# A change to a kernel

A Trainium2 kernel in raw Bass. Each change is traced through the code before it is run; then its result is given, and at the end why.

## The inputs

From the reference program:

~~~python
D_MODEL = 1024
BATCH = 1
SEQ = 512
DEPTH = 2
CHUNK = 128
RET_HEADS = 4
RET_QK_DIM = 128
RET_V_DIM = 256
RET_QK_WIDTH = RET_HEADS * RET_QK_DIM
RET_V_WIDTH = RET_HEADS * RET_V_DIM
GMLP_GROUPS = 4
GMLP_WIDTH = D_MODEL
GMLP_GROUP_DIM = GMLP_WIDTH // GMLP_GROUPS
POOL_WINDOWS = (2, 4, 8, 16)
POOL_GROUPS = 4
POOL_WIDTH = D_MODEL
POOL_GROUP_DIM = POOL_WIDTH // POOL_GROUPS
N_BRANCH = 3
BRANCH_WIDTH = D_MODEL
D_FF = 4 * D_MODEL
N_MOD = 6
ROPE_BASE = 10000.0
EPS = 1e-6
SPLITS = (RET_QK_WIDTH, RET_QK_WIDTH, RET_V_WIDTH, RET_V_WIDTH,
          GMLP_WIDTH, GMLP_WIDTH, POOL_WIDTH, N_BRANCH * D_MODEL)
D_IN = 2 * RET_QK_WIDTH + 2 * RET_V_WIDTH + 2 * GMLP_WIDTH + POOL_WIDTH + N_BRANCH * D_MODEL
N_A_LAYERS = DEPTH // 2
N_B_LAYERS = DEPTH - N_A_LAYERS
A_HEADS = 16
A_HEAD_DIM = D_MODEL // A_HEADS
A_QKV_WIDTH = 3 * A_HEADS * A_HEAD_DIM
Q_BLOCK = 128
B_GROUPS = ((128, 1), (512, 4), (2048, 16))
B_N_GROUPS = len(B_GROUPS)
B_HEADS_PER_GROUP = 8
def setup_inputs(seed=0):
    out = dict(first_inputs(seed))
    for name, value in second_inputs(seed + 1).items():
        if name != "x":
            out[name + "_2"] = value
    return out
def setup_inputs(seed=0):
    import zlib
    import numpy as np
    out = dict(_drawn_inputs(seed))
    spreads = {}
    factors = {'norm1': 4.821,
     'norm2': 3.449,
     'bs_gmlp': 2.72,
     'vnorm_gmlp': 8.0,
     'b_pool': 29.19,
     'kv_norm_g_2': 3.232,
     'ffn_conv_b_2': 2.869}
    for name, (base, spread) in spreads.items():
        noise = np.random.default_rng([zlib.crc32(name.encode()), seed]).standard_normal(out[name].shape)
        drawn = base * np.exp(spread * noise) if base else spread * noise
        out[name] = __import__('jax').numpy.asarray(drawn.astype(out[name].dtype))
    for name, factor in factors.items():
        out[name] = (out[name] * factor).astype(out[name].dtype)
    return out
~~~

## The kernel

This version passes the check below. Parts that the changes do not touch are left out, as marked.

~~~python
from contextlib import ExitStack, contextmanager
import numpy as np
import concourse.bass as bass
from concourse import mybir
F32 = mybir.dt.float32
F32R = mybir.dt.float32r
I32 = mybir.dt.int32
ACT = mybir.ActivationFunctionType
ALU = mybir.AluOpType
AX = mybir.AxisListType
P = 128
S = 512
D = 1024
KT = D // P
TT = S // P
LAYERS = 2
R_HEADS, R_V = 4, 256
A_HEADS = 16
FF2 = 2816
SLABS = (8, 8, 6)
EPS = 1e-6
NEG = -1e30
RING = 4
# ... lines 24 to 26 left out
N_ADA = 6 * D // P
N_FIRST = 16
FIRST_ON_PE = (1,)
FIRST_MOD = (8, 0, None, 9, 10, 2, 11, 3, 12, 4, 13, 5, 14, 6, 15, 7)
FIRST_SHIFT = tuple(n for n, m in enumerate(FIRST_MOD) if m is None)
# ... lines 32 to 35 left out
FFN2_TILES = 2 * sum(SLABS) + 8 * len(SLABS)
TILES = LAYERS * LAYER_TILES + (16 + 8 + 8 + FFN2_TILES) + (12 + 12 + 12 + 4 + FFN2_TILES)
C_ID, C_ONES, C_FOLD, C_CAUSAL, C_EDGE = 0, P, 2 * P, 3 * P, 4 * P
# ... lines 39 to 45 stand in the diff
class Count:
    def __init__(self, start=0):
        self.n, self.off = start, None
    def value(self, back=0):
        return self.n - back if self.off is None else self.off + (self.n - back)
    def next(self, k=1):
        self.n += k
        return self.value()
# ... lines 54 to 61 left out
        for c, _, off, k in saved:
            c.off = i * k if off is None else off + i * k
        yield i
        for c, n, _, k in saved:
# ... lines 66 to 68 left out
def build(nc, stream, first, xT, cvec, pos, consts, decay, tables, vec1, ws, bs, vec2, wf, outT):
    with ExitStack() as ctx:
        def sb(name, shape, dt=F32):
            return ctx.enter_context(nc.sbuf_tensor(name, shape, dt))
        def sem(name):
            return ctx.enter_context(nc.semaphore(name))
# ... lines 75 to 88 left out
        A, B, M = act3[:, 0:KT], act3[:, KT:2 * KT], act3[:, 2 * KT:3 * KT]
        st = sb("st", [P, 4, S])
        with nc.sbuf_tensor("tabR", [P, 4, S], F32R) as tabR:
            pass
        tab = sb("tab", [P, 3072])
        with nc.sbuf_tensor("scrR", [P, 1280], F32R) as scrR:
            pass
        scr = sb("scr", [P, 1280])
        cst = sb("cst", [P, C_ALL])
        v1 = sb("v1", [P, LAYERS * V_ALL])
        v2 = sb("v2", [P, W_ALL])
# ... lines 100 to 102 left out
        cs = sb("cs", [P, 3, 8])
# ... lines 104 to 107 left out
        stat = sb("stat", [P, 16])
        pb = ctx.enter_context(nc.psum_tensor("pb", [P, 8, S], F32))
        dec = tab[:, 0:2048].rearrange("p (h s) -> p h s", h=R_HEADS)
        cosT, sinT = tab[:, 2048:2560], tab[:, 2560:3072]
        dist, tri = tab[:, 2048:3072], tab[:, 2560:3072]
        wsT = scr[:, 0:512].rearrange("p (g t) -> p g t", g=4)
        bsb = scr[:, 512:1024].rearrange("p (g t) -> p g t", g=4)
        ident, fold = cst[:, C_ID:C_ID + P], cst[:, C_FOLD:C_FOLD + 16]
        zT = tab[:, 0:S]
        rows = tab[:, S:2 * S]
# ... lines 118 to 123 stand in the diff
        sT_at = [0, 512, 896, 1152]
        Osq = [yF[:, h * 2 * S:(h + 1) * 2 * S] for h in range(2)]
        r_head = lambda h: yF[:, (4 + h % 2) * S:(5 + h % 2) * S]
# ... lines 127 to 136 left out
        edgeA = st[:, 1]
# ... lines 138 to 209 left out
        r_tok = stat[:, 8:12]
# ... lines 211 to 218 left out
        half_full = sem("half_full")
        token_full = sem("token_full")
        bank_free = sem("bank_free")
# ... lines 222 to 227 stand in the diff
        layer_done = sem("layer_done")
        c_act = sem("c_act")
        r_turned = sem("r_turned")
        c_in = sem("c_in")
        x_in = [sem(f"x_in{n}") for n in range(4)]
# ... lines 233 to 239 stand in the diff
        h_pool = sem("h_pool")
        dec_in = sem("dec_in")
        c_spread = sem("c_spread")
        c_seen = sem("c_seen")
        ws_seen = sem("ws_seen")
        ws_in = sem("ws_in")
        trig_arg = sem("trig_arg")
        trig = sem("trig")
# ... lines 248 to 253 left out
        squared = sem("squared")
        sq_sum = sem("sq_sum")
        rs_ready = sem("rs_ready")
        rs_full = sem("rs_full")
        summed = sem("summed")
        rooted = sem("rooted")
# ... lines 260 to 336 left out
        def _(sp):
            freed = Count()
            def into_ring(n):
                sp.wait_ge(lo_ready, freed.next())
                sp.dma_start(raw[:, n % RING], stream[n]).then_inc(landed[n % RING], 16)
# ... lines 342 to 351 stand in the diff
            into_ring(0)
            into_place(3, 4)
# ... lines 354 to 359 left out
            sp.dma_start(cst[:, C_FOLD:C_EDGE], consts[:, C_FOLD:C_EDGE]).then_inc(fold_in, 16)
            early = 3 * RING
            for n in range(RING, early):
                into_ring(n)
                if n == early - 4:
                    sp.dma_start(tab[:, 0:2048], decay).then_inc(dec_in, 16)
            with repeat(sp, (TILES - early) // RING, {freed: RING}) as i:
                for s in range(RING):
                    sp.wait_ge(lo_ready, freed.next())
                    sp.dma_start(raw[:, s], stream[bass.ds(i * RING + (early + s), 1)].rearrange("a p c -> (a p) c")
                                 ).then_inc(landed[s], 16)
            for half, n, size in OUTS:
                c = HALF[half]
                sp.wait_ge(out_ready, KT * half + n + size)
                sp.dma_start(outT[:, n:n + size, c], act3[:, n:n + size, c]).then_inc(out_done, 16)
            sp.wait_ge(out_done, 16 * len(OUTS))
# ... lines 376 to 382 stand in the diff
                for k in range(1, KT - 2):
                    pool.wait_ge(squared, sq.next())
                    pool.tensor_tensor(A[:, 0], A[:, 0], A[:, k], ALU.add)
                    pool.drain()
                for k, c, full in ((KT - 2, HALF[0], 1), (KT - 2, HALF[1], 0), (KT - 1, HALF[1], 1)):
                    pool.wait_ge(squared, sq.next(2 if k == KT - 2 and not full else 1))
                    pool.tensor_tensor(A[:, 0, c], A[:, 0, c], A[:, k, c], ALU.add)
# ... lines 390 to 392 left out
            def sum_last():
                pool.wait_ge(squared, sq.next())
                for k in range(1, KT - 3):
                    pool.wait_ge(squared, sq.next())
                    pool.tensor_tensor(A[:, 0], A[:, 0], A[:, k], ALU.add)
                    pool.drain()
                for half, c in enumerate(HALF):
                    for k in (KT - 3,) if half else (KT - 3, KT - 2):
                        pool.wait_ge(squared, sq.next(2 if half else 1))
# ... lines 402 to 404 left out
            def sum_all(double=False, split=False):
                for k in range(KT):
                    pool.wait_ge(squared, sq.next(2 if double else 1))
# ... lines 408 to 412 left out
                if split:
                    pool.sem_inc(late_added, 1)
                    pool.wait_ge(late_rounded, lr.next())
                    pool.tensor_tensor(sumL, A[:, 0], sumH.bitcast(F32), ALU.subtract)
                    pool.drain()
                pool.sem_inc(sq_sum, 1)
            sq.next(KT)
            for k in range(POOL_RESTS):
                if k < RING:
                    pool.wait_ge(hi_ready, k + 1)
                    pool.tensor_tensor(lo[:, k], raw[:, k], hi[:, k].bitcast(F32), ALU.subtract)
                    pool.drain().then_inc(lo_ready, 1)
# ... lines 425 to 430 stand in the diff
                pool.dma_start(scr[:, 512:1024], bs[span(l, 1)].to_broadcast([P, 512])).then_inc(ws_in, 16)
                pool.wait_ge(ws_in, vecs.next(32))
                pool.sem_inc(ws_seen, 1)
# ... lines 434 to 450 left out
            pool.wait_ge(layer_done, 1 + LAYERS)
# ... lines 452 to 470 left out
            pool.wait_ge(y_ready, 56 * LAYERS + 8)
# ... lines 472 to 491 left out
            for p in range(B_PAIRS):
                if p >= 2:
                    pool.wait_ge(b_total, p - 1)
                for u in (1, 2):
                    for hp in range(2):
                        pool.wait_ge(bT_exp, 2 * (4 * p + u) + hp + 1)
                        total = summed_B(p, hp)
                        if u == 1:
                            first, second = (yF[:, (2 * n + hp) * S:(2 * n + hp + 1) * S] for n in range(2))
# ... lines 501 to 514 left out
        def _(pe):
# ... lines 516 to 519 left out
            on, ss, rs, squares, rounded = Count(1), Count(), Count(), Count(), Count()
            pe.sem_inc(tile_done, 4)
            pe.sem_inc(o_full, 1)
# ... lines 523 to 568 left out
            def spread_c():
                for k in range(KT):
                    ins = pe.matmul(pb[:, 6 + k // 4, k % 4 * P:(k % 4 + 1) * P], cs[:, 1, k:k + 1].to_broadcast([P, P]),
                                    ident, start=True, stop=True)
# ... lines 573 to 579 left out
            def tiles_N(groups, aH, aL, ada=False):
                with repeat(pe, groups, {tiles: RING + 4 * ada, banks: RING}):
                    for s in range(RING):
                        pe.wait_ge(lo_ready, tiles.next(5 if ada and s == 3 else 1))
                        for t in range(TT):
# ... lines 585 to 592 left out
                            if s == RING - 1 and t < TT - 1:
                                ins.then_inc(token_full, 1)
                        ins.then_inc(tile_done, 1)
# ... lines 596 to 606 stand in the diff
                for j in range(KT):
# ... lines 608 to 632 stand in the diff
                        pe.matmul(pb[:, s], w_of[:, s, k * P:(k + 1) * P], a[:, k],
                                  start=k == 0 and w_of is hi and a is hH, stop=False)
                def rounded_in(k):
# ... lines 636 to 641 left out
                keep_busy(4, RING)
# ... lines 643 to 734 left out
            def half_sums(half):
                pe.wait_ge(sq_sum, ss.next())
                pe.wait_ge(squared, squares.next(2 if half else KT))
# ... lines 738 to 741 left out
                ins.then_inc(summed, 1)
            def half_spread(half):
                pe.wait_ge(rs_ready, rs.next())
# ... lines 745 to 748 left out
                ins.then_inc(rs_full, 1)
# ... lines 750 to 757 left out
            def final_mean(half):
                pe.wait_ge(sq_sum, ss.next())
                for k in (0, KT - 2, KT - 1) if half else (0, KT - 1):
                    if k:
                        pe.wait_ge(squared, squares.next((2 if k == KT - 2 else 1) if half else KT))
                    ins = pe.matmul(pb[:, 4 + half, HALF[0]], meanF.to_broadcast([P, P]), A[:, k, HALF[half]],
                                    start=k == 0, stop=k == KT - 1)
                ins.then_inc(summed, 1)
# ... lines 766 to 800 left out
            def late_sums():
                pe.wait_ge(sq_sum, ss.next())
                squares.next(8)
                column_of(0, A[:, 0], True, True).then_inc(summed, 1)
# ... lines 805 to 808 left out
            def second_of_two():
                column_of(1, B[:, 0], False, True).then_inc(summed, 1)
            def late_mean():
                pe.wait_ge(sq_sum, ss.next())
                squares.next(8)
                pe.matmul(pb[:, 5], meanR[:].to_broadcast([P, P]), sumH, start=True, stop=False)
                pe.matmul(pb[:, 5], meanR[:].to_broadcast([P, P]), sumL, start=False, stop=True).then_inc(summed, 1)
            def late_spread(double=False):
                pe.wait_ge(rs_ready, rs.next())
                for n, r in enumerate((r_tok, r_first)[0:1 + double]):
                    for t in range(TT):
                        ins = pe.matmul(pb[:, 5 + n, t * P:(t + 1) * P], r[:, t:t + 1].to_broadcast([P, P]), ident,
                                        start=True, stop=True)
                ins.then_inc(rs_full, 1)
            def gated_pairs(ada=False):
                with repeat(pe, 4, {tiles: RING + 4 * ada, banks: RING}):
                    for s in range(RING):
                        if s % 2:
# ... lines 827 to 832 stand in the diff
            first_norm()
            for l in range(LAYERS):
# ... lines 835 to 843 left out
                v_tok = act3[:, KT:2 * KT].rearrange("p (j a) s -> p j (a s)", j=TT)
# ... lines 845 to 864 left out
                def square_sum(h):
# ... lines 866 to 869 left out
                    pe.matmul(pb[:, mean_bank(h)], onesR[:].to_broadcast([P, P]), sqL(h), start=False, stop=True
                              ).then_inc(summed, 1)
# ... lines 872 to 1073 left out
            def values_A(p):
                last = p == A_HEADS // 2 - 1
# ... lines 1076 to 1244 left out
        def _(act):
# ... lines 1246 to 1249 left out
            act.sem_inc(bank_free, 4)
# ... lines 1251 to 1267 left out
            def to_st(s, scale=1.0, bias=0.0, func=ACT.Identity, bank=None):
                act.wait_ge(st_free, stf.next())
                b = s if bank is None else bank
                act.activation(st[:, s:s + 1], pb[:, b:b + 1], func, bias=bias, scale=scale).then_inc(bank_free, 1)
            def tiles_T(n, drain, uses_st=True, last=False, peel=False, ada=False, x_steps={}):
# ... lines 1273 to 1302 left out
            sums = Count()
            def square(k):
                act.activation(act3[:, at(k)], x[:, at(k)], ACT.Square).then_inc(squared, 1)
            def root(a=0, b=4):
                act.wait_ge(summed, sums.next())
                act.activation(stat[:, 8 + a:8 + b], pb[:, 4, a:b], ACT.Sqrt, bias=epsc, scale=1.0 / D).then_inc(rooted, 1)
            xa, hs = Count(), Count()
            def to_x_halved(shift, peel=False):
                def square_of(k, c):
                    act.wait_ge(x_added, xa.next())
                    act.activation(A[:, k, c], x[:, k, c], ACT.Square).then_inc(squared, 1)
                def rounded(half, k):
                    c = HALF[half]
                    act.wait_ge(h_scaled, hs.next())
                    act.activation(hH[:, k, c], st[:, k % 4, c], ACT.Identity, bias=shift[:, k:k + 1]).then_inc(h_rounded, 1)
# ... lines 1318 to 1341 left out
            def to_late(dst, gain, double=False, second=None):
                def work(k):
                    act.wait_ge(x_added, xa.next())
                    act.activation(dst[:, k], x[:, k], ACT.Identity, bias=0.0, scale=gain[:, k:k + 1]).then_inc(h_rounded, 1)
                    square(k)
                    if double:
                        act.activation(B[:, k], x[:, k], ACT.Square, scale=v2[:, W_FIN1 + k:W_FIN1 + k + 1]).then_inc(squared, 1)
# ... lines 1349 to 1352 left out
            la = Count()
            def wide_rows():
                tick(0)
                act.wait_ge(late_added, la.next())
                act.activation(sumH, A[:, 0], ACT.Copy).then_inc(late_rounded, 1)
                act.wait_ge(summed, sums.next())
                act.activation(rows, pb[:, 5], ACT.Abs_reciprocal_sqrt, bias=epsc, scale=-2.0)
                act.drain()
                act.activation(root_sq, rows, ACT.Square).then_inc(rooted, 1)
            def late_tiles(work, func=ACT.Sqrt):
                act.activation(cs[:, 2, 0:1], epsc, func)
                tick(0)
                for n in range(KT):
                    done.next()
# ... lines 1367 to 1373 stand in the diff
                if double:
                    act.wait_ge(second_mean, 1)
                    act.activation(r_tok, stat2[:, 4:8], ACT.Sqrt).then_inc(rooted, 1)
                act.wait_ge(rs_full, spreads.next())
                act.activation(rows, pb[:, 5], ACT.Copy).then_inc(r_copied, 1)
            def round_h(shift=None, tick_at=None):
                for k in range(KT):
                    if k == tick_at:
                        tick(0)
# ... lines 1383 to 1388 stand in the diff
                if k % 2 == 0:
# ... lines 1390 to 1399 stand in the diff
                act.activation(hi[:, s], raw[:, s], ACT.Copy).then_inc(hi_ready, 1)
            first_hi(0)
            for k in range(KT):
                act.wait_ge(xr_ready, k + 1)
                act.wait_ge(mod_ready, k + 1)
                scale, shift = geff[:, k:k + 1], mod[:, k:k + 1]
                act.activation(hH[:, k], A[:, k], ACT.Identity, bias=shift, scale=scale).then_inc(h_rounded, 1)
# ... lines 1407 to 1409 left out
                    act.wait_ge(h_pool, k - 3)
                act.activation(st[:, k % 4], A[:, k], ACT.Identity, bias=shift, scale=scale)
# ... lines 1412 to 1421 stand in the diff
                tiles_T(16, drain, ada=ada)
            of, means, oa = Count(1), Count(), Count()
            for l in range(LAYERS):
                def drain_to(first, func):
                    def drain(i, s):
                        act.activation(act3[:, at(i * RING + s + first), :], pb[:, s:s + 1], func
                                       ).then_inc(bank_free, 1)
                    return drain
                def drain_tok(first, func):
                    def drain(i, t):
                        act.activation(act3[:, bass.ds(i + first + 2 * t, 1), :], pb[:, t:t + 1], func
                                       ).then_inc(bank_free, 1)
# ... lines 1434 to 1443 left out
                def root_of(h):
                    act.wait_ge(summed, sums.next())
# ... lines 1446 to 1449 left out
                    act.activation(rr_head(h), r_head(h), ACT.Square).then_inc(rooted, 1)
# ... lines 1451 to 1470 left out
                act.activation(stat[:, 8:12], stat[:, 12:16], ACT.Sqrt).then_inc(rooted, 1)
                tiles_T(8, drain_to(0, ACT.Gelu_apprx_tanh), uses_st=False, ada=True)
                for n in range(KT):
# ... lines 1474 to 1477 left out
                    act.activation(A[:, n], pb[:, s], ACT.Copy).then_inc(bank_free, 1)
# ... lines 1479 to 1498 left out
            def conv_ffn(layer):
                wide_rows()
                first = 0
                for j, n in enumerate(SLABS):
                    def gate(m):
                        s = 2 * m % RING + 1
                        act.wait_ge(conv_done, cv.next())
                        act.activation(A[:, s], A[:, s], ACT.Silu).then_inc(gated, 1)
                    if j:
                        tick(0)
                    for i in range(2 * n):
# ... lines 1510 to 1519 left out
                        act.activation(A[:, s], st[:, s], ACT.Identity, scale=w, bias=b).then_inc(c_ready, 1)
                        if i % 2 == 0 and m:
                            act.wait_ge(product, pr.next())
                            act.activation(midH[:, m - 1], A[:, 2 * (m - 1) % RING], ACT.Copy).then_inc(product_hi, 1)
# ... lines 1524 to 1529 left out
            def split_hi(first):
                for n in range(8):
# ... lines 1532 to 1536 left out
                    act.activation(halved[:, first + n], st[:, s], ACT.Copy).then_inc(qk_hi, 1)
# ... lines 1538 to 1545 left out
            act.activation(lf[:, 3], lf[:, 2], ACT.Ln, bias=1.0).then_inc(e_ready, 1)
            split_hi(8)
            act.activation(cs[:, 2, 0:1], epsc, ACT.Exp)
            for g in range(2):
                for s in range(RING):
                    tick(s)
                if g:
                    act.wait_ge(max_full, 1)
                    for a in (0, 64):
                        act.activation(mRow[a:a + 16], pb[0:16, 7], ACT.Copy, scale=-1.0).then_inc(max_row, 1)
# ... lines 1556 to 1564 left out
            def exps_A(p):
                for n, (j, hp) in enumerate(A_BLOCKS):
# ... lines 1567 to 1570 left out
                    act.activation(probsA(p, hp, j), pb[:, a_bank(p, hp, j), a_col(j):a_col(j) + S - j * P], ACT.Exp,
                                   bias=negc[:, h:h + 1]).then_inc(sT_exp, 1)
# ... lines 1573 to 1593 left out
            def max_rows():
                act.wait_ge(b_max, 1)
                for a in (0, 64):
                    act.activation(cRow[a:a + 8], pb[0:8, 6], ACT.Copy, scale=-1.0).then_inc(b_max_row, 1)
                    act.activation(mRow[a:a + 8].rearrange("p (r b) -> p r b", r=4), by_residue(pb[0:8, 6]), ACT.Copy,
                                   scale=-1.0).then_inc(b_max_row, 1)
# ... lines 1600 to 1664 left out
            def final_square(k, c):
                act.wait_ge(x_added, xa.next())
                act.activation(A[:, k, c], x[:, k, c], ACT.Square).then_inc(squared, 1)
            def final_root(half):
                c = HALF[half]
                act.wait_ge(summed, sums.next())
                act.activation(root_y[:, 0, c], pb[:, 4 + half, HALF[0]], ACT.Abs_reciprocal_sqrt, bias=epsc, scale=-2.0)
                act.drain()
                act.activation(root_y[:, 1, c], root_y[:, 0, c], ACT.Square).then_inc(rooted, 1)
            act.activation(cs[:, 2, 0:1], epsc, ACT.Abs_reciprocal_sqrt)
# ... lines 1675 to 1679 left out
            for half, c in enumerate(HALF):
# ... lines 1681 to 1684 left out
        def _(dve):
            split, drained = Count(), Count(4)
            land = [Count() for _ in range(RING)]
# ... lines 1688 to 1693 stand in the diff
            def ada_sum(s, m):
                w = raw[:, s].rearrange("p (a e) -> p a e", a=2)
                dve.tensor_tensor_reduce(w, w, c_all, 1.0, 0.0, ALU.mult, ALU.add, m).then_inc(lo_ready, 1)
            four = stat[:, 0:4]
# ... lines 1698 to 1713 left out
            rf = Count()
# ... lines 1715 to 1765 left out
            roots = Count()
            def newton(bank, y, v, t, scale):
                dve.wait_ge(rooted, roots.next())
# ... lines 1769 to 1825 left out
            def rstd():
                newton(pb[:, 4, 0:4], stat[:, 8:12], stat[:, 12:16], stat[:, 4:8], 1.0 / D)
                dve.sem_inc(rs_ready, 1)
            def add_halved(gate, gain, shift, peel=False):
# ... lines 1830 to 1832 left out
                def rstd_of(half):
                    a, b = 2 * half, 2 * half + 2
                    newton(pb[:, 4, a:b], stat[:, 8 + a:8 + b], stat[:, 12 + a:12 + b], stat[:, 4 + a:4 + b], 1.0 / D)
                    dve.sem_inc(rs_ready, 1)
# ... lines 1837 to 1860 left out
                dve.wait_ge(rs_full, rf.next())
# ... lines 1862 to 1874 left out
                dve.wait_ge(rs_full, rf.next())
# ... lines 1876 to 1884 left out
            def add_to_x(n, last=False, gate=None, final=False, peel=False):
                def add(i, s):
# ... lines 1887 to 1892 left out
                    ins = dve.drain()
                    if final:
# ... lines 1895 to 1933 stand in the diff
            dve.drain()
            dve.wait_ge(c_spread, 1)
            def first_sum(n):
# ... lines 1937 to 1940 left out
                if m < 8:
                    dve.tensor_tensor_reduce(w, w, c_all, 1.0, bias[:, k:k + 1], ALU.mult, ALU.add, mod[:, k:k + 1])
# ... lines 1943 to 1945 left out
            def first_vector(k):
                first_sum(FIRST_MOD.index(8 + k))
                if k in FIRST_ON_PE:
                    dve.wait_ge(shift_full, 1)
                    dve.tensor_tensor(mod[:, k:k + 1], pb[:, SHIFT_BANK[0], 0:1], bias[:, k:k + 1], ALU.add)
                else:
# ... lines 1952 to 1961 stand in the diff
                if k:
                    first_vector(k)
# ... lines 1964 to 1966 left out
            last = KT - 1
            dve.wait_ge(h_pool, 4)
            dve.tensor_scalar(st[:, last % 4], A[:, last], geff[:, last:KT], mod[:, last:KT], ALU.mult, ALU.add)
            for k in range(POOL_RESTS, KT):
                if k < last:
                    dve.wait_ge(h_full, k + 1)
                else:
# ... lines 1974 to 1983 stand in the diff
            dve.tensor_copy(csR[:, 0], cs[:, 1])
            dve.drain()
            dve.tensor_tensor(csR[:, 1], cs[:, 1], csR[:, 0].bitcast(F32), ALU.subtract)
            dve.tensor_tensor(bpps[:], v1[:, V_BP:V_BP + 8], v1[:, V_PS:V_PS + 8], ALU.mult)
            dve.wait_ge(trig, 2)
            dve.tensor_scalar(sinT, sinT, cst[:, C_SIGN:C_SIGN + 1], None, ALU.mult)
            dve.drain()
            sc, mixed = Count(), Count()
            def merge(i, s, first):
                if s % 2 == 0:
                    return
                g, b = st[:, s - 1:s], st[:, s:s + 1]
                n = at(i * 2 + s // 2 + 16)
                if first:
# ... lines 1998 to 2019 left out
            for l in range(LAYERS):
# ... lines 2021 to 2046 left out
                def head_rstd(h):
                    r, rr = r_head(h), rr_head(h)
                    dve.wait_ge(rooted, roots.next())
# ... lines 2050 to 2069 left out
                def y_ret(i, s):
# ... lines 2071 to 2075 left out
                    dve.sem_inc(st_free, 1)
                tiles_T(8, y_ret)
                dve.wait_ge(c_spread, l + 2)
                dve.sem_inc(c_seen, 1)
# ... lines 2080 to 2091 left out
                dve.wait_ge(rooted, roots.next())
# ... lines 2093 to 2100 left out
                for t in range(TT):
                    vt = act3[:, 8 + 2 * t:10 + 2 * t].rearrange("p a s -> p (a s)")
                    dve.tensor_scalar(vt, vt, stat[:, 8 + t:9 + t], None, ALU.mult).then_inc(v_normed, 1)
# ... lines 2104 to 2119 left out
                def pool_tile(n):
                    g, src, cur = n // 2, A[:, n], A[:, n]
                    turns = [scr[:, 0:S], scr[:, S:2 * S]]
# ... lines 2123 to 2145 left out
                for g in range(4):
                    tick(g, width=TILE if g else S)
                    done.next()
                    for e in range(2):
# ... lines 2150 to 2152 left out
                        dve.sem_inc(st_free, 1)
                def last_branch(i, s):
                    if s % 2:
# ... lines 2156 to 2164 left out
                        dve.sem_inc(st_free, 2)
# ... lines 2166 to 2169 left out
                def hidden(i, s):
                        n = at(i * RING + s)
                        u = st[:, s:s + 1]
# ... lines 2173 to 2175 left out
                        dve.sem_inc(st_free, 1)
# ... lines 2177 to 2179 left out
                    tiles_T(8, hidden)
                if l < LAYERS - 1:
                    first_vectors(l + 1)
# ... lines 2183 to 2188 stand in the diff
                    dve.sem_inc(layer_done, 1)
            gt, cr, ph = Count(), Count(), Count()
            def conv_ffn(layer):
                dve.wait_ge(rooted, roots.next())
                dve.scalar_tensor_tensor(root_sq, pb[:, 5], -0.5 * EPS, root_sq, ALU.add, ALU.mult)
# ... lines 2194 to 2196 left out
                first = 0
                for j, n in enumerate(SLABS):
                    def multiplied(m):
                        s = 2 * m % RING
                        dve.wait_ge(gated, gt.next())
                        dve.tensor_tensor(A[:, s], A[:, s], A[:, s + 1], ALU.mult)
                    if j:
                        tick(0)
                    for i in range(2 * n):
# ... lines 2206 to 2208 left out
                        dve.tensor_tensor(st[:, s], pb[:, s], rows, ALU.mult).then_inc(bank_free, 1)
# ... lines 2210 to 2254 left out
            dve.drain().then_inc(rs_ready, 1)
            rf.next()
            hs = Count()
            def tiles_split(scale, hi_at, dst):
# ... lines 2259 to 2261 left out
                for n in range(8):
# ... lines 2263 to 2267 left out
                    dve.scalar_tensor_tensor(st[:, s], pb[:, s], scale, rows, ALU.mult, ALU.mult).then_inc(bank_free, 1)
# ... lines 2269 to 2328 left out
            dve.sem_inc(bank_free, 2)
# ... lines 2330 to 2343 left out
            for n in range(24):
                s, scale = n % RING, 0.125 if n < 12 else 1.0
# ... lines 2346 to 2349 left out
                if n % 12 < 4:
                    dve.scalar_tensor_tensor(act3[:, n], pb[:, s], scale, rows, ALU.mult, ALU.mult).then_inc(bank_free, 1)
# ... lines 2352 to 2377 left out
            def biased(U):
# ... lines 2379 to 2381 left out
                for hp in range(2):
# ... lines 2383 to 2385 left out
                    dve.scalar_tensor_tensor(s, d, cst[:, h:h + 1], s, ALU.mult, ALU.add).then_inc(bT_biased, 1)
            def output(p, part):
# ... lines 2388 to 2393 left out
                else:
# ... lines 2395 to 2397 left out
                    else:
                        dve.drain()
                        dve.wait_ge(y_ready, 56 * LAYERS + 8 + sum(SLABS) + 8 + p)
# ... lines 2401 to 2441 left out
            def final_rstd(half):
                r, rr = root_y[:, 0, HALF[half]], root_y[:, 1, HALF[half]]
                dve.wait_ge(rooted, roots.next())
# ... lines 2445 to 2467 left out
def constants():
    f = np.float32
    c = np.zeros((P, C_ALL), f)
    i, j = np.arange(P)[:, None], np.arange(P)[None]
    c[:, C_ID:C_ID + P] = i == j
    c[:, C_FOLD:C_FOLD + 16] = i % 16 == np.arange(16)[None]
    c[:, C_ONES:C_ONES + P] = 1
    c[:, C_CAUSAL:C_CAUSAL + P] = np.where(j > i, f(NEG), f(0))
    for g in range(4):
        w = 2 ** (g + 1)
        c[:, C_EDGE + 16 * g:C_EDGE + 16 * g + 16] = w / np.minimum(np.arange(1, 17), w)
    half = P // 2
    freq = f(10000.0) ** (-np.arange(half, dtype=f) / f(half))
    c[:, C_FREQ] = np.concatenate([freq, freq])
# ... lines 2482 to 2487 stand in the diff
    decay = np.stack([np.where(rel >= 0, np.exp(lg * np.maximum(rel, 0)), 0) for lg in log_gamma], 1).astype(f)
    t = np.zeros((P, 3 * S), f)
    q, b = np.arange(P)[None] - i, np.arange(256)[None] - P
# ... lines 2491 to 2498 left out
    return c, decay.reshape(P, 2048), t
# ... lines 2500 to 2513 left out
def kernel(**inputs):
# ... lines 2515 to 2542 left out
    wo = tiles_t(a["b_w_out_2"][0])[:, :, 0:512].reshape(4, 2, P, 512).transpose(0, 2, 1, 3).reshape(4, P, TILE)
    parts += [tiles_t(a["b_w_q_2"][0]), tiles_t(wkv[:, 0:1536]), tiles_n(wkv[:, 1536:3072]), wo, *conv_ffn(1)]
    stream = np.concatenate(parts)
    late = iter(tiles_t(a["w_ada"][0][:, 0:D])[list(FIRST_ON_PE)])
    first = np.stack([next(late) if m is None else ada[0][m] for m in FIRST_MOD])
    assert stream.shape == (TILES, P, TILE), stream.shape
    c, decay, tables = constants()
    vec1 = np.concatenate([columns(a[n][l]) for l in range(LAYERS) for n in (
        "norm1", "norm2", "b_ada", "vnorm_gmlp", "b_pool", "pool_scale")], 1)
    bf = np.ascontiguousarray(np.broadcast_to(a["a_b_f_2"][0][None], (P, 16)))
    cw, final = a["ffn_conv_w_2"], columns(a["final_norm"])
    vec2 = np.concatenate([columns(a["kv_norm_g_2"]), columns(a["mix_norm_g_2"]), columns(a["ffn_norm_g_2"]),
                           columns(a["final_norm_g_2"]), final, columns(cw), columns(a["ffn_conv_b_2"]), bf], 1)
    data = {
# ... lines 2557 to 2563 stand in the diff
        "vec2": vec2,
        "wf": np.ascontiguousarray(w[:, 3072:].reshape(KT, P, 16).transpose(1, 0, 2).reshape(P, 128)),
    }
# ... lines 2567 to 2571 left out
    return np.ascontiguousarray(r.results[0]["outT"].transpose(1, 0, 2).reshape(D, S).T)[None]
~~~

## The check

Each version is built for the chip and then run in the instruction-level simulator with its race detector on. The run must end, and the outputs must be finite and agree with the reference within bounds. A version can fail by a data race, a semaphore race, a deadlock, NaN or inf, wrong values, a read of memory that it has not written, or a refusal by the build. The simulator fills memory that was never written with NaN and refuses most reads of bytes that still belong to an earlier tile.

## Change 1, to the kernel above

~~~diff
--- before.py
+++ after.py
@@ -39,7 +39,8 @@
 C_FREQ = C_EDGE + 4 * 16
 C_SIGN, C_EPS, C_HALFPI = C_FREQ + 1, C_FREQ + 2, C_FREQ + 3
 C_SLOPE = C_FREQ + 4
-C_ALL = C_SLOPE + 24
+C_MEAN = C_SLOPE + 24
+C_ALL = C_MEAN + 1
 V_N1, V_N2, V_ADA, V_GAIN, V_BP, V_PS, V_ALL = 0, 8, 16, 64, 72, 80, 88
 W_KV, W_MIX, W_FFN, W_FIN, W_FIN1, W_CW, W_CB, W_BF, W_ALL = 0, 8, 24, 40, 48, 56, 56 + 264, 56 + 352, 56 + 368
 UP = 2 * FF2 // P
@@ -118,6 +119,8 @@
         ones, causal = cst[:, C_ONES:C_ONES + P], cst[:, C_CAUSAL:C_CAUSAL + P]
         edge = cst[:, C_EDGE:C_EDGE + 64].rearrange("p (g t) -> p g t", g=4)
         epsc = cst[:, C_EPS:C_EPS + 1]
+        mean_col, one_row = cst[:, C_MEAN:C_MEAN + 1], cst[0:1, C_SIGN:C_SIGN + 1]
+        first_root, first_rows = tab[:, 0:S], tab[:, S:2 * S]
         Mf = act3[:, 2 * KT:3 * KT].rearrange("p k s -> p (k s)")
         sT = [Mf[:, h * 1280:(h + 1) * 1280] for h in range(2)]
         rT = Mf[:, 2560:3072]
@@ -222,6 +225,9 @@
         st_free = sem("st_free")
         setup_in = sem("setup_in")
         pos_in = sem("pos_in")
+        pos_row = sem("pos_row")
+        pos_spread = sem("pos_spread")
+        fill_ready = sem("fill_ready")
         vec_in = sem("vec_in")
         tab_in = sem("tab_in")
         ws_ready = sem("ws_ready")
@@ -233,7 +239,7 @@
         freq_in = sem("freq_in")
         fold_in = sem("fold_in")
         vec1_in = sem("vec1_in")
-        half_squares = sem("half_squares")
+        pair_squares = sem("pair_squares")
         mod_ready = sem("mod_ready")
         xr_ready = sem("xr_ready")
         h_full = sem("h_full")
@@ -342,10 +348,6 @@
             def into_place(a, b):
                 for m in range(a, b):
                     sp.dma_start(first_at(m), first[m]).then_inc(first_in[m], 16)
-            sp.dma_start(cs[:, 0], cvec).then_inc(c_in, 16)
-            sp.dma_start(scr[:, 0:S].bitcast(I32), pos).then_inc(pos_in, 16)
-            sp.dma_start(cst[:, C_EDGE:C_ALL], consts[:, C_EDGE:C_ALL]).then_inc(freq_in, 16)
-            sp.dma_start(cst[:, 0:C_FOLD], consts[:, 0:C_FOLD]).then_inc(setup_in, 16)
             for n in range(4):
                 sp.dma_start(x[:, 2 * n:2 * n + 2], xT[:, 2 * n:2 * n + 2]).then_inc(x_in[n], 16)
             into_place(0, 3)
@@ -376,7 +378,6 @@
         @block.gpsimd
         def _(pool):
             pool.dma_start(v1[:], vec1).then_inc(vec1_in, 16)
-            pool.dma_start(v2[:], vec2).then_inc(vec_in, 16)
             banks, layers, vecs, sq, osq, osr, lr = Count(4), Count(), Count(), Count(), Count(), Count(), Count()
             def sum_squares():
                 pool.wait_ge(squared, sq.next())
@@ -425,6 +426,7 @@
                 pool.wait_ge(h_full, k + 1)
                 pool.tensor_tensor(hL[:, k], st[:, k % 4], hH[:, k].bitcast(F32), ALU.subtract)
                 pool.drain().then_inc(h_pool, 1)
+            pool.dma_start(v2[:], vec2).then_inc(vec_in, 16)
             for l in range(LAYERS):
                 pool.wait_ge(layer_done, layers.next())
                 pool.dma_start(scr[:, 0:512], ws[span(l, 1)].rearrange("a p c -> (a p) c")).then_inc(ws_in, 16)
@@ -596,11 +598,6 @@
             def keep_busy(n, bank=7):
                 for _ in range(n):
                     pe.matmul(pb[:, bank, 0:P], ident, ones, start=True, stop=True)
-            def column_sums(k, first, last):
-                for t in range(TT):
-                    ins = pe.matmul(pb[:, 4, t:t + 1], A[:, k, t * P:(t + 1) * P], ones[:, 0:1],
-                                    start=first and t == 0, stop=last and t == TT - 1)
-                return ins
             def shift_column(i):
                 n = FIRST_SHIFT[i]
                 pe.wait_ge(first_in[n], 16)
@@ -608,25 +605,27 @@
                     ins = pe.matmul(pb[:, SHIFT_BANK[i], 0:1], first_at(n)[:, j * P:(j + 1) * P], cs[:, 1, j:j + 1],
                                     start=j == 0, stop=j == KT - 1)
                 ins.then_inc(shift_full, 1)
-            def spread_rows():
-                pe.wait_ge(rs_ready, rs.next())
-                for t in range(TT):
-                    ins = pe.matmul(pb[:, 5, t * P:(t + 1) * P], stat[:, 8 + t:9 + t].to_broadcast([P, P]), ident,
-                                    start=True, stop=True)
-                ins.then_inc(rs_full, 1)
+            def warm_up():
+                pe.wait_ge(fill_ready, 1)
+                for _ in range(14):
+                    pe.matmul(pb[:, 1, 0:P], st[:, 0, 0:P], st[:, 0, 0:P], start=True, stop=True)
+            def spread_pos():
+                pe.wait_ge(freq_in, 16)
+                pe.wait_ge(pos_row, 1)
+                pe.matmul(pb[:, 2], one_row.to_broadcast([1, P]), scr[0:1, S:2 * S], start=True, stop=True
+                          ).then_inc(pos_spread, 1)
             def first_norm():
-                keep_busy(15, 1)
-                pe.wait_ge(half_squares, 1)
-                column_sums(0, True, False)
-                keep_busy(6, 1)
-                pe.wait_ge(half_squares, 2)
-                column_sums(4, False, True).then_inc(summed, 1)
+                for k in (0, 1):
+                    pe.wait_ge(squared, k + 1)
+                    pe.matmul(pb[:, 4], mean_col.to_broadcast([P, P]), A[:, k], start=k == 0, stop=False)
+                for n, k in enumerate((2, 4, 6)):
+                    pe.wait_ge(pair_squares, n + 1)
+                    ins = pe.matmul(pb[:, 4], mean_col.to_broadcast([P, P]), A[:, k], start=False, stop=k == 6)
+                ins.then_inc(summed, 1)
                 squares.next(KT)
-                keep_busy(6, 1)
-                spread_rows()
-                keep_busy(2, 1)
+                keep_busy(8, 1)
                 shift_column(0)
-                keep_busy(3, 1)
+                keep_busy(8, 1)
             def first_tiles():
                 def on(k, w_of, a, group):
                     for s in group:
@@ -827,6 +826,8 @@
                             tile_T(s, yH, yL, KT, (y_ready, y_k.value()) if s == 1 else None, ada)
                         else:
                             tile_T(s, hH, hL, ada=ada)
+            warm_up()
+            spread_pos()
             pe.wait_ge(setup_in, 16)
             pe.wait_ge(c_act, 1)
             spread_c()
@@ -1367,7 +1368,7 @@
                     if n + 1 < KT:
                         tick((n + 1) % RING)
                     work(n)
-            spreads = Count(4 * LAYERS - 1)
+            spreads = Count(4 * LAYERS - 2)
             def late_rows(double=False):
                 tick(0)
                 root()
@@ -1383,6 +1384,10 @@
                     act.wait_ge(h_scaled, hs.next())
                     act.activation(hH[:, k], st[:, k % 4], ACT.Identity, bias=0.0 if shift is None else shift[:, k:k + 1]
                                    ).then_inc(h_rounded, 1)
+            act.dma_start(cs[:, 0], cvec).then_inc(c_in, 16)
+            act.dma_start(scr[0:1, 0:S].bitcast(I32), pos).then_inc(pos_in, 16)
+            act.dma_start(cst[:, 0:C_FOLD], consts[:, 0:C_FOLD]).then_inc(setup_in, 16)
+            act.dma_start(cst[:, C_EDGE:C_ALL], consts[:, C_EDGE:C_ALL]).then_inc(freq_in, 16)
             act.wait_ge(c_in, 16)
             act.activation(cs[:, 1], cs[:, 0], ACT.Silu).then_inc(c_act, 1)
             for k in range(KT):
@@ -1390,10 +1395,11 @@
                     act.wait_ge(x_in[k // 2], 16)
                 square(k)
             act.wait_ge(freq_in, 16)
-            act.activation(cs[:, 2, 0:1], epsc, ACT.Sqrt)
-            act.wait_ge(trig_arg, 1)
-            act.activation(cosT, sinT, ACT.Abs)
-            root()
+            act.activation(cs[:, 2, 0:1], epsc, ACT.Abs_reciprocal_sqrt)
+            act.wait_ge(summed, sums.next())
+            act.activation(first_root, pb[:, 4], ACT.Abs_reciprocal_sqrt, bias=epsc, scale=-2.0)
+            act.drain()
+            act.activation(first_rows, first_root, ACT.Square).then_inc(rooted, 1)
             def first_hi(s):
                 split.next()
                 act.wait_ge(landed[s], land[s].next(16))
@@ -1412,10 +1418,12 @@
                 act.drain().then_inc(h_full, 1)
                 if k < RING - 1:
                     first_hi(k + 1)
-                elif k == RING - 1:
-                    act.activation(sinT, sinT, ACT.Sin).then_inc(trig, 1)
-                    act.activation(cosT, cosT, ACT.Sin, scale=-1.0, bias=cst[:, C_HALFPI:C_HALFPI + 1]
-                                   ).then_inc(trig, 1)
+            act.wait_ge(trig_arg, 1)
+            act.activation(cosT, sinT, ACT.Abs)
+            act.drain()
+            act.activation(sinT, sinT, ACT.Sin).then_inc(trig, 1)
+            act.activation(cosT, cosT, ACT.Sin, scale=-1.0, bias=cst[:, C_HALFPI:C_HALFPI + 1]
+                           ).then_inc(trig, 1)
             def pairs(ada=False):
                 def drain(i, s):
                     to_st(s, func=ACT.Identity if s % 2 else ACT.Sigmoid)
@@ -1688,6 +1696,7 @@
             lands = lambda n: {c: 16 * n for c in land}
             done = Count(4)
             ring = {split: RING, drained: RING, done: RING, **lands(1)}
+            dve.memset(st[:, 0, 0:P], 0.0).then_inc(fill_ready, 1)
             dve.sem_inc(lo_ready, 4)
             dve.sem_inc(st_free, 4)
             dve.sem_inc(o_normed, 1)
@@ -1895,39 +1904,34 @@
                         ins.then_inc(x_added, 1)
                 tiles_T(n, add, last=last, peel=peel, from_bank=True)
             dve.sem_inc(mix_free, 2)
-            dve.wait_ge(pos_in, 16)
-            dve.wait_ge(freq_in, 16)
             pi2 = 2 * np.pi
             c1 = 6.28125
             c2 = float(np.float32(round((pi2 - c1) * 2 ** 21) / 2 ** 21))
             c3 = float(np.float32(pi2 - c1 - c2))
             turns_i, turns = scr[:, 0:S].bitcast(I32), scr[:, S:2 * S]
-            dve.tensor_copy(turns, turns_i)
-            dve.drain()
-            dve.tensor_scalar(sinT, turns, cst[:, C_FREQ:C_FREQ + 1], None, ALU.mult)
+            def square_pair(n):
+                dve.wait_ge(squared, n + 2)
+                dve.tensor_tensor(A[:, n], A[:, n], A[:, n + 1], ALU.add)
+                dve.drain().then_inc(pair_squares, 1)
+            def whole_turns_off(c):
+                dve.scalar_tensor_tensor(sinT, turns, -c, sinT, ALU.mult, ALU.add)
+                dve.drain()
+            dve.wait_ge(pos_in, 16)
+            dve.tensor_copy(turns[0:1], turns_i[0:1])
+            dve.drain().then_inc(pos_row, 1)
+            dve.wait_ge(freq_in, 16)
+            dve.wait_ge(pos_spread, 1)
+            dve.tensor_scalar(sinT, pb[:, 2], cst[:, C_FREQ:C_FREQ + 1], None, ALU.mult)
             dve.drain()
             dve.tensor_scalar(turns_i, sinT, 1.0 / pi2, None, ALU.mult)
             dve.drain()
+            square_pair(2)
             dve.tensor_copy(turns, turns_i)
             dve.drain()
-            for c in (c1, c2, c3):
-                dve.scalar_tensor_tensor(sinT, turns, -c, sinT, ALU.mult, ALU.add)
-                dve.drain()
-            dve.tensor_scalar(sinT, sinT, 3.1415925, -3.1415925, ALU.min, ALU.max)
-            dve.drain().then_inc(trig_arg, 1)
+            square_pair(4)
+            whole_turns_off(c1)
+            square_pair(6)
             dve.sem_inc(layer_done, 1)
-            def square_pair(a, b, count):
-                dve.wait_ge(squared, count)
-                dve.tensor_tensor(A[:, a], A[:, a], A[:, b], ALU.add)
-                dve.drain()
-            square_pair(0, 1, 2)
-            square_pair(2, 3, 4)
-            square_pair(0, 2, 4)
-            dve.sem_inc(half_squares, 1)
-            square_pair(4, 5, 6)
-            square_pair(6, 7, 8)
-            square_pair(4, 6, 8)
-            dve.sem_inc(half_squares, 1)
             gain, bias = v1[:, V_N1:V_N1 + 8], v1[:, V_ADA:V_ADA + 16]
             dve.wait_ge(vec1_in, 16)
             dve.scalar_tensor_tensor(gain2[:], bias[:, 8:16], 1.0, gain, ALU.add, ALU.mult)
@@ -1952,10 +1956,13 @@
                     first_sum(FIRST_MOD.index(k))
                 dve.drain().then_inc(mod_ready, 1)
             first_sum(0)
-            rstd()
             first_sum(1)
             dve.drain().then_inc(mod_ready, 1)
-            dve.wait_ge(rs_full, rf.next())
+            dve.wait_ge(rooted, roots.next())
+            dve.scalar_tensor_tensor(first_rows, pb[:, 4], -0.5 * EPS, first_rows, ALU.add, ALU.mult)
+            dve.drain()
+            dve.scalar_tensor_tensor(pb[:, 5], first_rows, 1.5, first_root, ALU.add, ALU.mult)
+            dve.drain()
             for k in range(KT):
                 dve.tensor_tensor(A[:, k], x[:, k], pb[:, 5], ALU.mult)
                 dve.drain().then_inc(xr_ready, 1)
@@ -1974,10 +1981,13 @@
                     dve.drain()
                     dve.wait_ge(h_rounded, KT)
                 dve.tensor_tensor(hL[:, k], st[:, k % 4], hH[:, k].bitcast(F32), ALU.subtract).then_inc(h_ready, 1)
+            for c in (c2, c3):
+                whole_turns_off(c)
+            dve.tensor_scalar(sinT, sinT, 3.1415925, -3.1415925, ALU.min, ALU.max)
+            dve.drain().then_inc(trig_arg, 1)
             dve.wait_ge(setup_in, 16)
             dve.tensor_copy(onesR[:], ones[:, 0:1])
             dve.tensor_scalar(meanR[:], ones[:, 0:1], -0.5 / D, None, ALU.mult)
-            dve.wait_ge(vec_in, 16)
             hr.next(KT)
             dve.tensor_copy(idR[:], ident)
             dve.wait_ge(c_act, 1)
@@ -2183,6 +2193,7 @@
                     add_halved(40, geff, mod[:, 0:8])
                     dve.sem_inc(layer_done, 1)
                 else:
+                    dve.wait_ge(vec_in, 16)
                     dve.tensor_tensor(gain2[:], v2[:, W_FIN1:W_FIN1 + 8], v2[:, W_MIX:W_MIX + 8], ALU.mult)
                     dve.drain().then_inc(gain_ready, 1)
                     late_tiles(lambda k: late_rest(k, hH, hL, gain2), gate=40)
@@ -2482,6 +2493,7 @@
     c[:, C_SIGN] = np.where(np.arange(P) < half, 1, -1)
     c[:, C_EPS] = EPS
     c[:, C_HALFPI] = np.pi / 2
+    c[:, C_MEAN] = -0.5 / D
     c[:, C_SLOPE:C_SLOPE + 24] = np.exp2(-8.0 * np.arange(1, 25) / 24)
     log_gamma = np.log1p(-np.power(2.0, -5.0 - np.arange(R_HEADS)))
     rel = np.arange(S)[None] - i
@@ -2557,7 +2569,7 @@
         "stream": stream, "first": first,
         "xT": np.ascontiguousarray(a["x"][0].T.reshape(KT, P, S).transpose(1, 0, 2)),
         "cvec": columns(a["c"][0]),
-        "pos": np.ascontiguousarray(np.broadcast_to(a["positions"], (P, S))),
+        "pos": np.ascontiguousarray(a["positions"].reshape(1, S)),
         "consts": c, "decay": decay, "tables": tables, "vec1": vec1,
         "ws": np.ascontiguousarray(a["ws_gmlp"].transpose(0, 3, 1, 2).reshape(LAYERS, P, 512)),
         "bs": a["bs_gmlp"].reshape(LAYERS, 512),
~~~

### Trace

1. Hunks in diff order:
   - Constants: `C_MEAN` column, `C_ALL` grows by one. New views `mean_col`, `one_row`, `first_root`=tab[:,0:512], `first_rows`=tab[:,512:1024].
   - Semaphores `pos_row`, `pos_spread`, `fill_ready`; `half_squares` becomes `pair_squares`.
   - SP loses four loads (cs, pos, two cst parts). Pool's v2 load moves after its `POOL_RESTS` loop.
   - PE: `column_sums` and `spread_rows` go. `warm_up` (bank 1) and `spread_pos` (bank 2) come; `first_norm` uses bank 4.
   - ACT: four loads, `spreads` start 7 to 6, new root into tab, Sin work moved later.
   - DVE: memset of st; position arithmetic cut up around `square_pair`; new rstd into bank 5; c2 and c3 moved behind the hL loop; `vec_in` wait moved to the last layer.
   - Host: `C_MEAN` value, pos [1,512].

2. Constants. `C_EDGE:C_ALL` is loaded under `freq_in` and includes `C_MEAN`. PE passes `pe.wait_ge(freq_in, 16)` in `spread_pos` before `first_norm` reads `mean_col`. `one_row` is row 0 of `C_SIGN`, and 0 < 64 gives 1. The matmul is K=1: lhsT [1,128], rhs [1,512], output one bank of 512 fp32 columns, which is legal. Closed.

3. Does `warm_up` read written bytes? `dve.memset(st[:, 0, 0:P], 0.0).then_inc(fill_ready, 1)` is waited on with value 1. The output is bank 1, finite zeros. ACT rewrites st slot 0 only after `mod_ready` and `xr_ready`, whose first DVE increments follow `pos_spread`, a PE increment behind the warm-up matmuls; MATMULs complete in program order. Closed.

4. Position row. ACT loads scr[0:1,0:512]; DVE waits `pos_in` 16, copies row 0 to `turns[0:1]`, and drains with `pos_row`. PE waits 1, writes bank 2, increments `pos_spread`. DVE waits it before reading `pb[:, 2]`, then writes all of `turns_i` and `turns`. A single PSUM tensor input is legal on VectorE. Later PE tiles in bank 2 need `h_rounded`, which lies after that DVE read. Closed.

5. Squares. ACT raises `squared` from 1 to 8. PE waits 1 and 2 for k=0,1; DVE waits 4, 6, 8 for n=2,4,6 and raises `pair_squares` 1, 2, 3; PE waits 1, 2, 3. Start is at k=0, stop at k=6. The column is -0.5/D, so bank 4 holds -0.5 times the mean; `scale=-2.0` with epsc yields 1/sqrt(mean+eps). No cycle: DVE needs only `pos_spread` from PE, and PE issues that before `first_norm`.

6. Counts. `root()` took one `sums`, the new code takes one. `rstd()` took one `roots` and raised `rs_ready`; PE's `rs.next()`, its `rs_full` increment and DVE's `rf.next()` all go with it, and `spreads` falls by one. These agree. The Newton step is r·(1.5 + (-0.5·mean - 0.5·EPS)·r²), correct, written as fp32 to bank 5, drained before the read.

7. tab overlap: `first_root` and `first_rows` share tab[:,0:2048] with the decay load, which SP issues after the n=8 ring load. Ring tile 8 needs slot releases beyond the initial four and, by Pool's loop, `h_full` counts that follow DVE's xr work. Closed as far as printed. Whether `SHIFT_BANK` or `keep_busy(4, RING)` meets bank 4 before DVE's read rests on left-out lines.

8. v2: Pool's load precedes its layer loop; DVE waits `vec_in` 16 before `gain2` in the last layer. Other engines' v2 reads in `to_late` come after `gain_ready`-dependent work, mostly left out. Not decided here, nothing visible against it.

9. Split position arithmetic: who else uses scr while `turns` is live? `turns` is `scr[:, S:2 * S]`, columns 512 to 1024 on all partitions. DVE now runs `whole_turns_off(c1)`, `square_pair(6)`, then `dve.sem_inc(layer_done, 1)`. Only after the whole xr loop and the hL tail does it run:
   `for c in (c2, c3): whole_turns_off(c)`
   each of which reads `turns`. Formerly c1, c2, c3, the clamp and `trig_arg` all preceded `layer_done`.

10. Who waits on `layer_done`? Pool: `pool.wait_ge(layer_done, layers.next())`, with `layers` at Count(), so the first value is 1. That is reached by the early increment. Pool then issues the ws load to scr[:,0:512] and `pool.dma_start(scr[:, 512:1024], bs[span(l, 1)].to_broadcast([P, 512]))`: exactly the bytes of `turns`.

11. Does Pool's earlier work delay it past c3? Before that wait Pool runs its `POOL_RESTS` loop, waiting on `hi_ready` and `h_full` k+1, both from ACT. `h_full` rests on `xr_ready` and `mod_ready` of that k, all raised by DVE before its hL tail. No wait there depends on anything DVE raises after c2 or c3. The v2 load between is only issued, without a completion wait by Pool.

12. Does DVE's side provide the order? `dve.wait_ge(h_pool, 4)` makes DVE follow Pool, the wrong direction. In the tail DVE still waits `h_full` and `h_rounded` up to KT, so c2 starts late while Pool can be free. The bs load has only `layer_done` ≥ 1 before it. The Trainium skill's overview says that engines synchronize only through semaphores, and that unsynced concurrent access to the same memory is a real hazard. `trig_arg`, raised after c3, is waited on by ACT alone, not by Pool before the load.

13. The consequence: the bs DMA writes scr[:,512:1024] with no order against DVE's c2 and c3 reads. If it lands first, bs values times c2 enter the rotary angle as well; but the unordered pair is there whichever lands first.

14. Weighing: the counts and the new norm hold up. The bs load against the `turns` reads is unordered on every schedule and arises near the start, before any output could be compared. Any wrong angle would follow from it. The forecast is a data race on scr columns 512 to 1024.

Verdict before the run: it fails with a data race (chance of passing: 4 in 100).

### Result

The version failed with a data race.

~~~text
RaceCondition: Single-core race (core 0)
READ(scr) without proper synchronization with prior op WRITE(scr) that updates ws_in to 32, but this READ only waited on ws_in >= 0. The prior op is SDMA packets on SWDGE queue 0 (qPoolDynamic) engines 0,1,2,3,4,5,6,7,8,9,10,11,12,13,14,15 (#3 on engine 0).
Prior Instruction I-199 :  PL DMACopy out=[dt.float32@scr_set+512:[[1280, 128], [1, 512]]] in=[dt.float32@bs_set:[[0, 128], [1, 512]]] queue=qPoolDynamic mode=Copy oob_is_err=True cce_op=AluOpType.bypass single_packet=False ant_dge_precooked=False  update:S[ws_in]+=16
Current Instruction I-15601 : DVE TensorScalarPtr out=[dt.float32@tab_set+2560:[[3072, 128], [1, 512]]] in=[dt.float32@scr_set+512:[[1280, 128], [1, 512]], -0.0019354820251464844, dt.float32@tab_set+2560:[[3072, 128], [1, 512]]] op0=AluOpType.mult reverse0=False op1=AluOpType.add reverse1=False apply_transpose=False is_tensor_scalar_addr=False is_scalar_tensor_tensor=True is_tensor_tensor_scan=False negate_second_output=False 
  F
~~~

## Trying a fix

Steps 10 to 13 found this fault. I-199 is the bs load raising `ws_in`; I-15601 is the c2 pass reading `turns`, its scalar -0.0019354820 being -c2. The early `layer_done` increment must follow the c3 drain, which keeps the split arithmetic.

~~~diff
--- before.py
+++ after.py
@@ -1932,5 +1932,4 @@
             whole_turns_off(c1)
             square_pair(6)
-            dve.sem_inc(layer_done, 1)
             gain, bias = v1[:, V_N1:V_N1 + 8], v1[:, V_ADA:V_ADA + 16]
             dve.wait_ge(vec1_in, 16)
@@ -1984,4 +1983,5 @@
             for c in (c2, c3):
                 whole_turns_off(c)
+            dve.sem_inc(layer_done, 1)
             dve.tensor_scalar(sinT, sinT, 3.1415925, -3.1415925, ALU.min, ALU.max)
             dve.drain().then_inc(trig_arg, 1)
~~~

Pool issues its scr loads only after DVE has drained its last read of `turns`, and `layer_done` still counts once. DVE's printed waits up to there need `h_pool` 4 and ACT's `h_rounded`, none behind Pool's wait, so no cycle shows. The chief risk is a second fault later in the run, such as the moved `vec_in` wait or the `spreads` count, likely sound but resting partly on left-out lines. Chance of passing: 85 in 100.

The patched version passed the check.

The run confirms that the move cures the race and that nothing later fails the check; the patched version was not run on a chip. "DVE's printed waits up to there" also include `vec1_in`, `c_spread`, `shift_full` and `rooted`, none raised behind Pool's wait. The split arithmetic stays. The ws load into `scr[:, 0:512]` is now held too, though only the bs load overlaps `turns`: its chance to overlap the norm work is given up. So the "must" of the try is too strong: a wait of Pool for `trig_arg` 1 between the ws and the bs load would order the bs load alone (not run).

## Why change 1 failed

The rule is on the Trainium skill's page "Trainium Architecture — The Big Picture": engines synchronize only through semaphores, and unsynced concurrent access to one memory is a real hazard. Before the change, `layer_done` was raised behind a drain that followed every read of `turns`, so that one increment protected both halves of `scr` from Pool's loads. A chip could be harmed too: bs values landing first would enter the rotary angle (not run).

The trace in hindsight. The forecast was right, by the reported cause. Steps 9 to 12 decided it.

Step 12 says DVE waits "`h_full` and `h_rounded` up to KT": `h_full` is waited only for `k < last`, which no pass of the loop meets, since `POOL_RESTS` is 7; `h_rounded` alone is waited, to 8.

Steps 7 and 8 rested on left-out lines about banks and v2 readers. The patched version keeps those lines of change 1, so the check settles both doubts in the simulator.

To carry over. When part of a computation is moved later on one engine, check each access of a shared buffer that now follows a semaphore increment left in place: it must still be ordered, by moving that increment behind it and its drain or by another wait, against the conflicting accesses that the increment releases on other engines and DMA queues.
